# A change to a kernel

A Trainium2 kernel in raw Bass. Each change is traced through the code before it is run; then its result is given, and at the end why.

## The inputs

From the reference program:

~~~python
D_MODEL = 1024
BATCH = 1
SEQ = 512
DEPTH = 1
FOX_HEADS = 4
FOX_HEAD_DIM = D_MODEL // 16
RET_HEADS = 4
RET_HEAD_DIM = D_MODEL // 16
GDN_HEADS = 4
GDN_HEAD_DIM = D_MODEL // 8
FOX_WIDTH = FOX_HEADS * FOX_HEAD_DIM
RET_WIDTH = RET_HEADS * RET_HEAD_DIM
GDN_WIDTH = GDN_HEADS * GDN_HEAD_DIM
D_MIX = FOX_WIDTH + RET_WIDTH + GDN_WIDTH
Q_BLOCK = 128
RET_CHUNK = 128
GDN_CHUNK = 64
CONV_WIDTH = 4
RET_ANGLE_BASE = 10000.0
N_GROUPS = 4
EXPERTS_PER_GROUP = 8
TOP_K_EXPERTS = 2
EXPERT_FF = D_MODEL // 4
NORM_EPS = 1e-6
IN_SPLITS = (FOX_WIDTH, FOX_WIDTH, FOX_WIDTH, FOX_HEADS,
             RET_WIDTH, RET_WIDTH, RET_WIDTH, RET_WIDTH,
             GDN_WIDTH, GDN_WIDTH, GDN_WIDTH, GDN_WIDTH, GDN_HEADS, GDN_HEADS)
D_IN = sum(IN_SPLITS)
kernel_name = "hybrid_fox_retnet_gdn_hmoe"
F32 = jnp.float32
~~~

The reference program's inputs, by name, type and shape:

~~~text
x: float32 [1, 512, 1024]
norm1_w: float32 [1, 1024]
w_in: float32 [1, 1024, 3852]
fox_forget_bias: float32 [1, 4]
gdn_conv_w: float32 [1, 4, 1536]
gdn_a_log: float32 [1, 4]
gdn_dt_bias: float32 [1, 4]
gdn_norm_w: float32 [1, 128]
w_out: float32 [1, 1024, 1024]
norm2_w: float32 [1, 1024]
router_group_w: float32 [1, 1024, 4]
router_group_b: float32 [1, 4]
router_expert_w: float32 [1, 1024, 32]
router_expert_b: float32 [1, 4, 8]
expert_w1: float32 [1, 4, 8, 1024, 256]
expert_w3: float32 [1, 4, 8, 1024, 256]
expert_w2: float32 [1, 4, 8, 256, 1024]
final_norm_w: float32 [1024]
~~~

## The kernel

This version passes the check below. Parts that the changes do not touch are left out, as marked.

~~~python
from contextlib import ExitStack
import math
import numpy as np
import concourse.bass as bass
from concourse import mybir
F32 = mybir.dt.float32
F32R = mybir.dt.float32r
BF16 = mybir.dt.bfloat16
I32 = mybir.dt.int32
U32 = mybir.dt.uint32
ACT = mybir.ActivationFunctionType
ALU = mybir.AluOpType
AX_X = mybir.AxisListType.X
P = 128
D = 1024
S = 512
T = S // P
KC = D // P
# ... lines 19 to 28 left out
PAIRS = NE // 2
# ... lines 30 to 47 left out
OUTB = [(0, 512), (512, 256), (768, 256)]
# ... lines 49 to 220 left out
def build(nc, consts, x, turned, lead, w_in, foxb, alog, dtb, gnw, w_out, n2w, rgw, rgb, rew, reb,
          ew1, ew3, ew2, fnw, out):
    KB = 1024
# ... lines 224 to 234 left out
    with ExitStack() as ctx:
        def at(name, shape, offset, dt=F32):
            return nc.alloc_sbuf_tensor_at(name, shape, dt, offset=BASE + offset)
        def sem(name):
            return ctx.enter_context(nc.semaphore(name))
# ... lines 240 to 245 left out
        tri, ident, strict = const("tri"), const("ident"), const("strict")
# ... lines 247 to 355 left out
        pb = [ctx.enter_context(nc.psum_tensor(f"bank{i}", [P, 512], F32)) for i in range(8)]
        full = [sem(f"full{i}") for i in range(8)]
        free = [sem(f"free{i}") for i in range(8)]
        s_const = sem("s_const"); s_const2 = sem("s_const2"); s_lead = sem("s_lead"); s_xt = [sem(f"s_xt{i}") for i in range(4)]; s_par = sem("s_par")
        s_x = [sem(f"s_x{i}") for i in range(2)]
        raw_full = [sem(f"raw_full{i}") for i in range(3)]
        whi_done = sem("whi_done"); wlo_done = sem("wlo_done"); half_used = sem("half_used")
        ssx_done = sem("ssx_done"); first_low = sem("first_low"); xlo_done = sem("xlo_done"); tok_scaled = sem("tok_scaled"); ssx_dve = sem("ssx_dve"); hhi_done = sem("hhi_done")
        act_self = sem("act_self"); dve_self = sem("dve_self"); pool_self = sem("pool_self")
        tap0_done = sem("tap0_done"); silu_done = sem("silu_done")
        z_in = sem("z_in"); gexp_in = sem("gexp_in"); gexp_done = sem("gexp_done"); gates_done = sem("gates_done")
        cum_done = sem("cum_done"); rows_done = sem("rows_done"); cexp_done = sem("cexp_done")
        vb_done = sem("vb_done"); s_bw = sem("s_bw"); s_cB = sem("s_cB"); s_gB = [sem(f"s_gB{t}") for t in range(T)]; xe_done = sem("xe_done")
        sq_done = sem("sq_done"); root_done = sem("root_done"); ss_read = sem("ss_read"); kt_done = sem("kt_done")
        d_raw = sem("d_raw"); d_exp = sem("d_exp"); og_done = sem("og_done"); or_done = sem("or_done"); ds_ready = sem("ds_ready")
        di_ready = sem("di_ready"); qg_ready = sem("qg_ready")
        uinit = sem("uinit")
        y_copied = sem("y_copied")
        rot_done = sem("rot_done")
        pe_ready = sem("pe_ready"); pf_ready = sem("pf_ready"); foxl_done = sem("foxl_done"); stg_ready = sem("stg_ready"); gsq_read = sem("gsq_read"); scores_read = sem("scores_read")
        zg_done = sem("zg_done"); sqr_done = sem("sqr_done"); ssr_done = sem("ssr_done"); rtr_done = sem("rtr_done")
        mixr_done = sem("mixr_done"); mixg_done = sem("mixg_done"); silu2_done = sem("silu2_done"); s_x2 = sem("s_x2in")
        s_out = sem("s_out")
        def psum(name):
            return pb[BANK[name][0]]
# ... lines 381 to 396 left out
        def vb4(name, r=slice(0, P)):
# ... lines 398 to 408 left out
        x2 = at("x2", [P, T, D], R3)
        W1_AT = [125 * KB, 93 * KB, 29 * KB, R3]
# ... lines 411 to 416 left out
        fnr = at("fnr", [KC, P], 177 * KB)
# ... lines 418 to 420 left out
        w1 = [at(f"w1_{i}", [P, 2, KC * FF], W1_AT[i]) for i in range(4)]
        w3 = [at(f"w3_{i}", [P, 2, KC * FF], W3_AT[i]) for i in range(4)]
        w2 = [at(f"w2_{i}", [P, 2, 2 * D], W2_AT[i]) for i in range(3)]
        xT = at("xT", [P, KC, P], 173 * KB)
        xg = [at(f"xg{i}", [P, D], R3 + (16 + 4 * i) * KB) for i in range(3)]
        oy = [at(f"oy{i}", [P, D], oy0 + 4 * i * KB) for i in range(2)]
# ... lines 427 to 438 left out
        TG = at("TG", [P, T, PAIRS, 4], R3 + 38 * KB)
        slot = at("slot", [P, PAIRS, 3], ix0 + 224 + 4 * PAIRS)
        Mb = at("Mb", [P, T * NE], R3 + 39 * KB, BF16)
        rankb = at("rankb", [P, P], R3 + 39 * KB + 256, BF16)
        onesb = at("onesb", [P, P], R3 + 39 * KB + 512, BF16)
# ... lines 444 to 449 stand in the diff
        r1 = lambda i: rtA[:, 656 + 4 * i:660 + 4 * i]
        gm, gmx, gsum, gp, _, _, mm1, e2, den, gate0, gate1, ss2, r2, ssf, rf = (r1(i) for i in range(15))
        ssp = rtA[:, 740:756]
        cmax = rtA[:, 720:721]
        npf = rtA[:, 721:722]
# ... lines 455 to 460 left out
        h2d = nc.dram_tensor("h2d", [S, D], F32, kind="Internal")
        yd = nc.dram_tensor("yd", [2 * S, D], F32, kind="Internal")
        w1v, w3v = (e.rearrange("q p (a n) -> q p a n", a=2) for e in (ew1, ew3))
        outv = out[0].rearrange("(t p) d -> t p d", p=P)
        s_rw = sem("s_rw"); ss2_done = sem("ss2_done"); s_h2d = sem("s_h2d")
        rf_done = sem("rf_done"); one_set = sem("one_set"); pass_done = sem("pass_done"); rw_ready = sem("rw_ready"); ssp_done = sem("ssp_done"); ssp_sum = sem("ssp_sum"); r2_done = sem("r2_done")
        rexp_in = sem("rexp_in"); rexp_done = sem("rexp_done")
        m_done = sem("m_done"); route_done = sem("route_done")
        slots_freed = sem("slots_freed")
        w1_full = [sem(f"w1_full{i}") for i in range(4)]
# ... lines 471 to 479 stand in the diff
        FNB = (1, 2)
        LAST = [(0, 3), (4, 7), (5, 6), (0, 3)]
        acc_done = sem("acc_done")
        ssf_done = sem("ssf_done"); fin_done = sem("fin_done")
        def third(p, u):
            return p * (6 if u % 3 == 0 else 5) + u // 3
        def passes(e, unit, start):
            start(0)
            e.wait_ge(route_done, 1)
            n = e.value_load(npi[0:1, 0:1], min_val=1, max_val=S // CAP)
            with e.Fori(0, n) as p:
                for u in range(PAIRS):
                    unit(p, u)
                e.sem_inc(pass_done, 1)
                with e.If(p + 1 < n):
                    start(p + 1)
            return n
# ... lines 497 to 500 left out
        def _(sp):
            def tokens(t):
                sp.dma_start(X0[:, t, :], x[0, t * P:(t + 1) * P, :]).then_inc(s_x[t // 2], 16)
            def turned_tokens(i):
                sp.dma_start(xt0[:, 2 * i:2 * i + 2, :].rearrange("p c n -> p (c n)"),
                             turned[:, 2 * i * S:(2 * i + 2) * S]).then_inc(s_xt[i], 16)
# ... lines 507 to 528 left out
            for dst, src in ((PDT[:, :], dtb[0:1, :].broadcast_to([P, 4])),
                             (PAL[:, :], alog[0:1, :].broadcast_to([P, 4])),
                             (PFB[:, :], foxb[0:1, :].broadcast_to([P, 4])),
                             (PRB[:, 0:NG], rgb[0:1, :].broadcast_to([P, NG])),
                             (PRB[:, NG:], reb.rearrange("a g e -> a (g e)").broadcast_to([P, NE])),
                             (PGN[:, :], gnw[0:1, :].broadcast_to([P, P]))):
# ... lines 535 to 540 left out
            def keys_in():
                for h in range(NH):
                    sp.dma_start(cB8[:, h, :].rearrange("p (t n) -> p t n", t=T),
                                 cbd.ap()[0:1].rearrange("o (t h) p -> o h t p", h=NH)[:, h].broadcast_to([P, T, P])
                                 ).then_inc(s_cB, 16)
            def rows_in(t):
                sp.dma_start(gB[t], cbd.ap()[1:2, NH * t:NH * (t + 1), :].rearrange("o (a b) n -> o a b n", a=2).broadcast_to([P, 2, 2, P])
                             ).then_inc(s_gB[t], 16)
            sp.wait_ge(zero_set, 1)
            for g in range(5, GR_IN + 4):
# ... lines 551 to 561 left out
                if 5 <= g < 13:
                    sp.dma_start(yd.ap().rearrange("(a p) d -> a p d", p=P)[g - 5], zt[:, :]).then_inc(s_zero, 16)
# ... lines 564 to 569 left out
            def load_w2(u):
                if u == PAIRS - 1:
                    sp.dma_start(w2[u % 3][:, 0, :], ew2[u][:, 0:2 * D]).then_inc(w2_half, 16)
                    sp.dma_start(w2[u % 3][:, 1, :], ew2[u][:, 2 * D:]).then_inc(w2_full[u % 3], 16)
# ... lines 574 to 589 left out
            sp.dma_start(n2p[:, :], n2w[0].rearrange("(c p) -> p c", p=P),
                         allow_slow_non_contiguous=True).then_inc(s_rw, 16)
            sp.dma_start(rw[:, :, 0:NG], rgw[0].rearrange("(c p) g -> p c g", p=P)).then_inc(s_rw, 16)
            sp.dma_start(rw[:, :, NG:], rew[0].rearrange("(c p) g -> p c g", p=P)).then_inc(s_rw, 16)
# ... lines 594 to 602 left out
            for n in range(NOUT):
# ... lines 604 to 609 left out
                cs = slice(OUTB[n][0], sum(OUTB[n]))
                sp.dma_start(h2d.ap().rearrange("(t p) d -> p t d", p=P)[:, :, cs], x2[:, :, cs]).then_inc(s_h2d, 16)
# ... lines 612 to 616 left out
            sp.wait_ge(ssp_done, 1)
            wait_read(sp, ("hTl",))
            wait_read(sp, ("hT", KC - 2))
            wait_read(sp, ("hT", KC - 1))
            sp.wait_ge(rows_half, 1)
# ... lines 622 to 628 stand in the diff
                for u in range(PAIRS - 3):
                    U = p * PAIRS + u
                    if u < 4:
                        sp.wait_ge(gate_full, U + 2)
                        load_w1(u + 4)
                        sp.wait_ge(up_full, U + 2)
# ... lines 635 to 637 left out
                    if 4 <= u < PAIRS - 4:
# ... lines 639 to 641 left out
                        else:
                            h = slice(0, HK * FF)
                            sp.dma_start(w3[3][:, :, h], w3v[PAIRS - 1][:, :, h]).then_inc(w3_half, 16)
                            h = slice(HK * FF, KC * FF)
# ... lines 646 to 648 left out
                    for u in range(4):
                        load_w1(u)
                        load_w3(u)
                    for u in range(3):
                        load_w2(u)
# ... lines 654 to 664 stand in the diff
        @block.tensor
        def _(pe):
            order = {0: list(ORDER_A), 1: list(ORDER_B)}
            def begin(name):
                b, n = BANK[name]
# ... lines 670 to 672 left out
                return pb[b]
            def end(ins, name):
                ins.then_inc(full[BANK[name][0]], 1)
            def granule(g, ready=None, between=None, tiles=range(T)):
# ... lines 677 to 680 left out
                for b in tiles if kind == "n" else range(2):
# ... lines 682 to 685 left out
                    for c, kc in enumerate(chunks):
                        if g in (4, 5) and b == 0:
                            pe.wait_ge(xlo_done, KC + kc + 1)
                        if kind == "n":
                            tk = slice(b * P, (b + 1) * P)
# ... lines 691 to 693 left out
                        else:
                            ch = slice(b * P, (b + 1) * P)
# ... lines 696 to 698 left out
                        for i, (l, r) in enumerate(terms):
# ... lines 700 to 707 left out
            def early_granule(g):
# ... lines 709 to 715 left out
                for c, kc in enumerate(chunks):
# ... lines 717 to 719 left out
                    for b in range(T):
                        tk = slice(b * P, (b + 1) * P)
                        for i, (l, r) in enumerate(((hHi0[:, kc, tk], hi[:, c, :]), (hHi0[:, kc, tk], lo[:, c, :]),
# ... lines 723 to 973 left out
            idb = ident.bitcast(BF16)
            def keep_running(n):
                for _ in range(n):
                    pe.matmul(pb[3][:, 0:256], idb[:, 0:P], idb[:, 0:256], start=True, stop=True)
# ... lines 978 to 981 left out
            for t in range(T):
# ... lines 983 to 985 left out
                if t < T - 1:
                    pe.matmul(ps[:, (t + 1) * NE:T * NE], onesb[:, :],
                              Mb[:, t * NE:(t + 1) * NE].unsqueeze(1).broadcast_to([P, T - 1 - t, NE]),
# ... lines 989 to 994 left out
            def first_rows(tiles):
                for t in tiles:
                    for c in range(KC):
                        m = pe.matmul(pb[1 + c // 4][:, (c % 4) * P:(c % 4 + 1) * P], x2[:, t, c * P:(c + 1) * P],
                                      sel[:, t, :, :], start=(t == 0 and c % 4 == 0), stop=(t == T - 1), skip_group_check=True)
                return m
            def columns(rows, q, at, a, b):
                for t in range(T):
                    m = pe.matmul(pb[0][:, at + a:at + b], rows[:, t, :, :], TG[:, t, q:q + 1, a:b], start=(t == 0), stop=(t == T - 1),
# ... lines 1004 to 1009 left out
            def turn(U, s, use):
                pe.wait_ge(gathered[s], use * 16 + 16)
                pe.wait_ge(xt_ready, 2 * U + 2)
                for c in range(KC):
                    m = pe.transpose(pb[1 + c // 4][:, (c % 4) * P:(c % 4 + 1) * P], xg[s][:, c * P:(c + 1) * P], ident)
                m.then_inc(xt_full, 1)
            def start(p):
                if isinstance(p, int):
                    pe.wait_ge(sel_ready, 1)
                    pe.wait_ge(xt_ready, 2)
# ... lines 1020 to 1023 left out
                    first_rows((2, 3)).then_inc(xt_full, 1)
# ... lines 1025 to 1032 left out
            def norm_rows(chunks):
                for c in chunks:
                    m = pe.matmul(pb[FNB[c // HK]][:, (c % HK) * P:(c % HK + 1) * P],
                                  ident[0:KC, c:c + 1].broadcast_to([KC, P]), fnr[:, :], start=True, stop=True,
                                  skip_group_check=True)
                return m
            def unit(p, u):
# ... lines 1040 to 1042 left out
                if u == 3:
                    pe.wait_ge(w1_half, 16)
                pe.wait_ge(xt_ready, 2 * U + 4)
                if u == PAIRS - 1:
                    pe.wait_ge(idx_ready, U + 2)
# ... lines 1048 to 1055 stand in the diff
                    for e in range(2):
                        r = slice(e * CAP, (e + 1) * CAP)
                        m = pe.matmul(pb[3][r, 0:FF], xT[:, c, r], w1[u % 4][:, e, c * FF:(c + 1) * FF],
                                      start=(c == 0), stop=(c == KC - 1), skip_group_check=True)
                m.then_inc(gate_full, 1)
# ... lines 1061 to 1067 left out
                for c in range(KC):
                    if u == PAIRS - 1 and c == HK:
                        pe.wait_ge(w3_full[3], (p * 4 + 3) * 16 + 16)
                    for e in range(2):
                        r = slice(e * CAP, (e + 1) * CAP)
                        m = pe.matmul(pb[7][r, 0:FF], xT[:, c, r], w3[u % 4][:, e, c * FF:(c + 1) * FF],
                                      start=(c == 0), stop=(c == KC - 1), skip_group_check=True)
# ... lines 1075 to 1080 stand in the diff
                    m = pe.transpose(pb[4][:, c * P:(c + 1) * P], hid[:, c, :], ident)
# ... lines 1082 to 1087 stand in the diff
                else:
                    pe.wait_ge(w2_half, p * 16 + 16)
                pe.wait_ge(oyA, U + 1)
                pe.wait_ge(oyB, U + 1)
                for n in range(2):
# ... lines 1093 to 1095 left out
                    for c in range(2):
                        for e in range(2):
                            r = slice(e * CAP, (e + 1) * CAP)
                            m = pe.matmul(pb[5 + n][r, :], hidT[:, c, r],
# ... lines 1100 to 1102 left out
            n = passes(pe, unit, start)
            for t in range(T):
                for i, b in enumerate(LAST[t]):
                    if t == 0:
                        pe.wait_ge((oyA, oyB)[i], n * PAIRS + 1)
                    if t == T - 1 and i == 0:
                        pe.wait_ge(acc_done, 1)
                    m = pe.matmul(pb[b][:, :], selT[:, t * P:(t + 1) * P], oy[1][:, i * 512:(i + 1) * 512], start=True, stop=t < 2)
# ... lines 1111 to 1120 stand in the diff
                used = PART_DONE[g - 2]
                if isinstance(used, int):
                    e.wait_ge(half_used, used)
                else:
                    wait_full(e, used)
            e.activation(high_of(g), raw_of(g), ACT.Copy).then_inc(whi_done, 1)
        @block.scalar
        def _(act):
            cnt = [0]
            def link(ins):
                cnt[0] += 1
                ins.then_inc(act_self, 1)
                act.wait_ge(act_self, cnt[0])
# ... lines 1134 to 1139 left out
            def high_part(c):
                act.wait_ge(s_xt[c // 2], 16)
                act.activation(hHi0[:, c, :], xt0[:, c, :], ACT.Copy, scale=n1p[:, c:c + 1]).then_inc(hhi_done, 1)
            def scaled_high(c):
                act.wait_ge(tok_scaled, c + 1)
                act.activation(hHi[:, c, :], xt0[:, c, :], ACT.Copy, scale=n1p[:, c:c + 1]).then_inc(hhi_done, 1)
# ... lines 1146 to 1156 left out
            act.activation(ssx, ssx, ACT.Sqrt, scale=1.0 / D, bias=epsm[:, :]).then_inc(ssx_done, 1)
            weight_high(act, 3)
            act.wait_ge(ssx_done, 2)
            def evac(n):
                kind, what, _, w = GROUPS[n]
                if kind == "n":
                    for t in range(T):
# ... lines 1164 to 1166 left out
                        cp = lambda dst, src: act.activation(dst, src, ACT.Copy, scale=rx[:, t:t + 1] if n < 2 else 1.0)
# ... lines 1168 to 1170 left out
                        elif what == "zb":
                            cp(mix[:, t, GW + 260:D], ps[:, 0:252])
# ... lines 1173 to 1183 left out
                    act.sem_inc(y_copied, 1) if what not in ("zb", "za", "rg") else act.sem_inc(z_in, 1)
                elif what in ("fq", "fk"):
                    for b in range(2):
                        name = ("y", n, b)
                        wait_full(act, name)
                        release(act.activation((fqT if what == "fq" else fkT)[:, b, :], psum(name)[:, :], ACT.Copy), name)
                    act.wait_ge(free[BANK[name][0]], BANK[name][1] + 1)
                    act.sem_inc(y_copied, 1)
                else:
                    for b in range(2):
# ... lines 1194 to 1199 left out
                        act.activation(cacc[i % 2][:, :], psum(name)[:, :], ACT.Copy,
# ... lines 1201 to 1217 left out
            def task(k):
# ... lines 1219 to 1245 left out
                elif k[0] == "silu":
                    act.wait_ge(z_in, 3)
                    act.activation(mix[:, :, 256:D], mix[:, :, 256:D], ACT.Silu).then_inc(silu2_done, 1)
# ... lines 1249 to 1289 left out
            for k in range(KSTEPS):
# ... lines 1291 to 1310 left out
                if k in RT:
                    name = ("rB", RT[k])
                    wait_full(act, name)
                    release(act.activation(oret[:, :, RT[k] * P:(RT[k] + 1) * P],
                                           psum(name)[:, :].rearrange("p (t n) -> p t n", t=T), ACT.Copy), name)
                if 1 <= k <= NFOX:
                    pr, t = FOX[k - 1]
                    for i in range(2):
# ... lines 1319 to 1322 left out
                        j = act.activation(PT[(k - 1) % 2][i][:, 0:t + 1, :],
                                           psum(name)[:, 0:(t + 1) * P].rearrange("p (j n) -> p j n", n=P), ACT.Copy)
# ... lines 1325 to 1332 left out
                if k >= 2:
# ... lines 1334 to 1336 left out
                    act.activation(hHi[:, pr, t * P:(t + 1) * P], psum(name)[:, 0:P], ACT.Copy)
                    release(act.activation(foxF[:, k - 2, :], psum(name)[:, 0:P], ACT.Copy), name)
            for q, chunks in enumerate(QUARTERS[1:]):
                for c in chunks:
# ... lines 1341 to 1344 left out
                    act.activation(hHi[:, c, :], psum(name)[:, :], ACT.Copy).then_inc(hhi_done, 1)
                weight_high(act, GR_IN + 2 + q)
            weight_high(act, GR_IN + 5)
            def squares_and_columns(n):
                for t in range(T):
# ... lines 1350 to 1353 left out
                    if n == NOUT - 1 and t == T - 2:
                        name = ("hT", KC - 2)
                        wait_full(act, name)
                        release(act.activation(x2T[:, KC - 2, 0:3 * P], psum(name)[:, 0:3 * P], ACT.Copy), name)
                if n == NOUT - 1:
                    act.sem_inc(ssp_done, 1)
                for c in () if n == NOUT - 1 else out_chunks(n):
                    name = ("hT", c)
                    wait_full(act, name)
                    release(act.activation(x2T[:, c, :], psum(name)[:, :], ACT.Copy), name)
# ... lines 1364 to 1371 left out
            act.activation(ss2, ss2, ACT.Sqrt, scale=1.0 / D, bias=eps).then_inc(ss2_done, 1)
# ... lines 1373 to 1377 left out
            def turned(U):
                act.wait_ge(xt_full, U + 2)
                act.wait_ge(up_full, U + 1)
                for c in range(HK):
                    m = act.activation(xT[:, c, :], pb[1][:, c * P:(c + 1) * P], ACT.Copy, scale=n2p[:, c:c + 1])
                m.then_inc(xt_ready, 1)
            def unit(p, u):
                U, s = p * PAIRS + u, u % 3
                act.wait_ge(gate_full, U + 2)
                if u == 0:
                    act.wait_ge(idx_ready, U + 3)
                act.activation(sa[:, :], pb[3][:, 0:FF], ACT.Silu, scale=slot[:, u, 0:1]).then_inc(sa_ready, 1)
                if u == PAIRS - 1:
                    act.wait_ge(selt_full, p + 1)
                    act.activation(selT[:, :], pb[0][:, :], ACT.Copy)
                act.wait_ge(ht_full, U + 2)
# ... lines 1394 to 1401 stand in the diff
                act.wait_ge(ssf_done, 2 * t + 1)
                act.activation(ssf[:, t:t + 1], ssf[:, t:t + 1], ACT.Sqrt, scale=1.0 / D, bias=eps).then_inc(ssf_done, 1)
        @block.gpsimd
        def _(pool):
            cnt = [0]
            def link(ins):
                cnt[0] += 1
                ins.then_inc(pool_self, 1)
                pool.wait_ge(pool_self, cnt[0])
# ... lines 1411 to 1413 left out
            def bc(m):
                return m.unsqueeze(1).broadcast_to([P, NH, P])
            pool.wait_ge(whi_done, 1)
            hc = slice(HK // 2, HK)
# ... lines 1418 to 1420 left out
            def task(k):
                if k[0] == "prep":
                    t = k[1]
                    i = t % 2
                    tk = slice(t * P, (t + 1) * P)
# ... lines 1426 to 1440 left out
            def rotary(r, n):
# ... lines 1442 to 1444 left out
                co = cosT.unsqueeze(2).broadcast_to([P, T, NH, 32])
                si = sinT.unsqueeze(2).broadcast_to([P, T, NH, 32])
# ... lines 1447 to 1466 left out
            for t in range(T):
                m4 = mix[:, t, GW:D].rearrange("p (h n) -> p h n", h=NH)
                j = pool.tensor_tensor(m4, m4, bc(PGN[:, :]), ALU.mult)
            j.then_inc(zg_done, 1)
            def by_heads(t):
                m4 = mix[:, t, GW:D].rearrange("p (h n) -> p h n", h=NH)
                pool.tensor_tensor(m4, m4, kbg[:, t, :, :], ALU.mult).then_inc(og_done, 1)
            def decayed_state(n):
                wait_read(pool, ("Sp", n - 1))
                decay = egl[:, 4 * n:4 * n + 4].unsqueeze(2).broadcast_to([P, NH, P])
                pool.tensor_tensor(Stg[:, :, :], St[:, :, :], decay, ALU.mult).then_inc(stg_ready, 1)
            for k in range(KSTEPS):
# ... lines 1479 to 1492 left out
                if k >= 2:
                    pr, t = FOX[k - 2]
                    tk = slice(t * P, (t + 1) * P)
# ... lines 1496 to 1502 left out
            for g in range(GR_IN, GR - 2):
                weight_low(g + 2)
                if g == GR_IN + 2:
                    pool.wait_ge(s_rw, 48)
                    pool.tensor_tensor(rw[:, :, :], rw[:, :, :], n2p[:, :].unsqueeze(2).broadcast_to([P, KC, NG + NE]),
                                       ALU.mult).then_inc(rw_ready, 1)
            pool.wait_ge(wlo_done, GR)
            for k in range(2):
                pool.dma_start(oy[k][:, 0:KC], fnw.rearrange("(p c) -> p c", c=KC)).then_inc(scattered[k], 16)
# ... lines 1512 to 1525 stand in the diff
            def unit(p, u):
                U, s = p * PAIRS + u, u % 3
                if u < PAIRS - 1:
                    scatter(U, u % 2)
                if u + 3 < PAIRS:
# ... lines 1531 to 1535 left out
                else:
                    scatter(p * PAIRS - 1, 1)
                    for k in range(2):
                        gather(p * PAIRS + k, k)
                gather(p * PAIRS + 2, 2)
# ... lines 1541 to 1547 stand in the diff
            def link(ins):
                cnt[0] += 1
                ins.then_inc(dve_self, 1)
                dve.wait_ge(dve_self, cnt[0])
            def v4(name):
# ... lines 1553 to 1558 left out
            for one_ahead in (idx_full, idx_ready, xt_full, xt_ready, xt_ready, gate_full, sa_ready, up_full, hid_ready, ht_full, ht_ready, oyA, oyB):
                dve.sem_inc(one_ahead, 1)
            dve.wait_ge(whi_done, 1)
            hc = slice(0, HK // 2)
# ... lines 1563 to 1568 left out
            for t in (1, 3):
# ... lines 1570 to 1573 left out
                dve.sem_inc(ssx_dve, 1)
# ... lines 1575 to 1609 left out
            def gates():
# ... lines 1611 to 1613 left out
                dtv = PDT[:, :].unsqueeze(1).broadcast_to([P, T, 4])
                fbv = PFB[:, :].unsqueeze(1).broadcast_to([P, T, 4])
# ... lines 1616 to 1640 left out
            def task(k):
# ... lines 1642 to 1645 left out
                elif k[0] == "gcum":
# ... lines 1647 to 1653 left out
                    dve.sem_inc(cum_done, 1)
                elif k[0] == "vt":
# ... lines 1656 to 1659 left out
                    dve.sem_inc(vb_done, 1)
# ... lines 1661 to 1665 left out
                elif k[0] == "ssT":
# ... lines 1667 to 1670 left out
                    dve.sem_inc(ss_read, 1)
# ... lines 1672 to 1680 left out
                elif k[0] == "ktv":
# ... lines 1682 to 1690 left out
                    dve.sem_inc(kt_done, 1)
# ... lines 1692 to 1698 left out
                elif k[0] == "prep":
# ... lines 1700 to 1719 left out
                    dve.tensor_tensor(Uc[i], Yc[i], id64.unsqueeze(1).broadcast_to([P, NH, HB]), ALU.add).then_inc(uinit, 1)
# ... lines 1721 to 1748 left out
            def gate_step(i):
                m = mix[:, :, GW + i * 2 * P:GW + (i + 1) * 2 * P].rearrange("p t (h n) -> p t h n", h=2)
                norm = rn.rearrange("p (t h) -> p t h", t=T)[:, :, 2 * i:2 * i + 2]
                dve.tensor_tensor(m, m, norm.unsqueeze(3).broadcast_to([P, T, 2, P]), ALU.mult).then_inc(mixg_done, 2)
# ... lines 1753 to 1758 left out
            for k in range(KSTEPS):
# ... lines 1760 to 1789 left out
                if k in RS:
# ... lines 1791 to 1799 left out
                    if k == max(RS):
                        wait_read(dve, name)
                        dve.sem_inc(scores_read, 1)
# ... lines 1803 to 1830 left out
            def retention_step():
                m = mix[:, :, 256:GW].rearrange("p t (h n) -> p t h n", h=NH)
                norm = ssx4.rearrange("p (t h) -> p t h", t=T)
                dve.tensor_tensor(m, m, norm.unsqueeze(3).broadcast_to([P, T, NH, HD]), ALU.mult).then_inc(mixr_done, 1)
# ... lines 1835 to 1840 left out
            dve.sem_inc(slots_freed, 1)
# ... lines 1842 to 1859 left out
            dve.sem_inc(slots_freed, 2)
# ... lines 1861 to 1948 left out
            def one_hots(U, q, rows=sel):
# ... lines 1950 to 1953 left out
                if TURNED[q]:
                    it = order.unsqueeze(1).broadcast_to([P, T, CAP])
                    for e in range(2):
                        ev = r4[:, :, 1 - e, q:q + 1]
                        j = dve.tensor_tensor(rows[:, :, e, :], it, ev.broadcast_to([P, T, CAP]), ALU.is_equal)
                else:
                    it = order.unsqueeze(1).broadcast_to([P, 2 * T, CAP]).rearrange("p (t e) n -> p t e n", t=T)
                    ev = r4[:, :, :, q:q + 1]
                    j = dve.tensor_tensor(rows[:, :, :, :], it, ev.broadcast_to([P, T, 2, CAP]), ALU.is_equal)
                j.then_inc(sel_ready, 1)
            def token_numbers(q, s, at, step, turned):
                link2(dve.tensor_scalar(emp[:, :], pb[0][:, at:at + 1], 0.0, 4.0 * 2 * S, ALU.is_equal, ALU.mult), step + 1)
                link2(dve.scalar_tensor_tensor(out=col(dsts, q), in0=pb[0][:, at:at + 1], scalar=-1.0, in1=emp[:, :],
                                               op0=ALU.add, op1=ALU.add), step + 2)
                dve.wait_ge(xt_full, turned + 1)
                dve.tensor_scalar(tok_i[s][:, :], col(dsts, q), (S - 1) | (4 * S), None, ALU.bitwise_and).then_inc(idx_ready, 1)
            def entries(U, q, s, turned):
                dve.wait_ge(idx_full, U + 2)
                dve.tensor_copy(slot[:, q, 0:3], pb[0][:, 1:4])
                token_numbers(q, s, 0, U * 2, turned)
            def turned(U):
                dve.wait_ge(xt_full, U + 2)
                dve.wait_ge(up_full, U + 1)
                dve.tensor_tensor(xT[:, 4:8, :], pb[2][:, :].rearrange("p (c n) -> p c n", n=P),
                                  n2p[:, 4:8].unsqueeze(2).broadcast_to([P, HK, P]), ALU.mult).then_inc(xt_ready, 1)
            def link2(ins, n):
                ins.then_inc(loop_self, 1)
                dve.wait_ge(loop_self, n)
            def unit(p, u):
                U, s = p * PAIRS + u, u % 3
                dve.wait_ge(sa_ready, U + 2)
                dve.wait_ge(up_full, U + 2)
                dve.wait_ge(ht_full, U + 1)
                v = lambda a: a.rearrange("q (p c) -> q p c", c=2)
                dve.scalar_tensor_tensor(out=hid[:, :, :].rearrange("q c p -> q p c"), in0=v(pb[7][:, 0:FF]),
                                         scalar=slot[:, u, 1:2], in1=v(sa[:, :]), op0=ALU.mult,
                                         op1=ALU.mult).then_inc(hid_ready, 1)
                if u + 1 < PAIRS:
                    turned(U + 1)
# ... lines 1993 to 2001 left out
                dve.wait_ge(scattered[o], (p * 8 + u // 2) * 16 + 16)
                dve.tensor_copy(dst_i[o][:, :], dsts[:, u:u + 1])
                for i, done in enumerate((oyA, oyB)):
# ... lines 2005 to 2008 left out
                    cs = slice(i * 512, (i + 1) * 512)
                    dve.scalar_tensor_tensor(out=oy[o][:, cs], in0=xg[s][:, cs], scalar=slot[:, u, 2:3], in1=pb[5 + i][:, :],
                                             op0=ALU.mult, op1=ALU.add).then_inc(done, 1)
            def start(p):
                if isinstance(p, int):
# ... lines 2014 to 2022 left out
                    turned(0)
                    dve.wait_ge(idx_full, 3)
                    dve.tensor_copy(slot[:, 0:2, 0:3], pb[0][:, 0:8].rearrange("p (k n) -> p k n", k=2)[:, :, 1:4])
                    token_numbers(0, 0, 0, 2, 0)
                else:
                    dve.tensor_scalar(rank, rank, -float(CAP), None, ALU.add).then_inc(next_rank, 1)
                    dve.wait_ge(next_rank, p)
                    for k in range(2):
                        one_hots(p * PAIRS + k, k)
                        entries(p * PAIRS + k, k, k, p * PAIRS)
                    turned(p * PAIRS)
                one_hots(p * PAIRS + 2, 2)
# ... lines 2035 to 2062 stand in the diff
_OUTS = [((1, S, D), "float32")]
def kernel(**inputs):
    import numpy as _np
    import concourse.bacc as _bacc
    from concourse import mybir as _mybir
# ... lines 2068 to 2072 left out
    laid = {"turned": _np.asarray(inputs["x"])[0].T.reshape(KC, P, S).transpose(1, 0, 2).reshape(P, KC * S),
            "lead": _np.concatenate([_np.asarray(inputs["norm1_w"])[0].reshape(KC, P).T,
                                     _np.asarray(inputs["gdn_conv_w"])[0].reshape(4, 12, P).transpose(2, 0, 1).reshape(P, 48)], 1)}
    for name in _INS:
# ... lines 2077 to 2082 left out
        if name == "expert_w2":
            a = a.reshape(NE, P, 2, 2, D // 2)[_np.array(HALVES)].transpose(0, 2, 4, 1, 3, 5).reshape(PAIRS, P, 4 * D)
# ... lines 2085 to 2087 left out
    for i, (shape, dtype) in enumerate(_OUTS):
# ... lines 2089 to 2093 left out
~~~

## The check

Each version is built for the chip and then run in the instruction-level simulator with its race detector on. The run must end, and the outputs must be finite and agree with the reference within bounds. A version can fail by a data race, a semaphore race, a deadlock, NaN or inf, wrong values, a read of memory that it has not written, or a refusal by the build. The simulator fills memory that was never written with NaN and refuses most reads of bytes that still belong to an earlier tile. The race detector takes semaphore waits and drains, with what follows from them, as order. Queue order serves between TensorE's matmuls and transposes, except in the row-tile case below; on another engine it does not order a compute instruction's write after an earlier compute instruction's read, whatever the distance. It also counts as data races, when nothing orders them, two engines on one PSUM bank and 32-partition quadrant, reads included; two matmuls from different row tiles of one tiling mode into one bank and quadrant; and two Pool instructions in which different Q7 cores both read or both write the same 16 partitions, the cores being counted from each operand's start partition. A wait on an engine's compute instruction covers its earlier compute instructions. Most reads of SBUF or PSUM bytes last written under another tensor's name are refused, padding included.

## Change 1, to the kernel above

~~~diff
--- before.py
+++ after.py
@@ -444,6 +444,7 @@
         yt = [at(f"yt{i}", [P, 2, D], W1_AT[2] + 8 * KB * i) for i in range(T)]
         jk = at("jk", [P, D], W1_AT[0])
         selT = at("selT", [P, S], W1_AT[0] + 4 * KB)
+        fnb = at("fnb", [P, D], W1_AT[0] + 8 * KB)
         zt = at("zt", [P, D], R3 + 32 * KB)
         rv4 = lambda a, n, w: (rtA if n == 0 else rtB)[:, a:a + T * w].rearrange("p (t n) -> p t n", t=T)
         Wt, rank, oh1, oh2, LG = rv4(0, 0, NE), rv4(128, 0, NE), rv4(256, 0, NE), rv4(384, 0, NE), rv4(512, 0, NG + NE)
@@ -471,9 +472,10 @@
         w3_full = [sem(f"w3_full{i}") for i in range(4)]
         w2_full = [sem(f"w2_full{i}") for i in range(3)]
         sel_ready = sem("sel_ready"); idx_full = sem("idx_full"); idx_ready = sem("idx_ready"); gathered = [sem(f"gathered{i}") for i in range(3)]
-        xt_full = sem("xt_full"); xt_ready = sem("xt_ready"); up_full = sem("up_full"); gate_full = sem("gate_full"); sa_ready = sem("sa_ready"); loop_self = sem("loop_self"); next_rank = sem("next_rank"); pool_step = sem("pool_step")
+        xt_full = sem("xt_full"); xt_ready = sem("xt_ready"); up_full = sem("up_full"); gate_full = sem("gate_full"); sa_ready = sem("sa_ready"); loop_self = sem("loop_self"); next_rank = sem("next_rank");
         hid_ready = sem("hid_ready"); ht_full = sem("ht_full"); ht_ready = sem("ht_ready")
-        oyA = sem("oyA"); oyB = sem("oyB"); scattered = [sem(f"scattered{i}") for i in range(2)]; s_fn = sem("s_fn")
+        oyA = sem("oyA"); oyB = sem("oyB"); scattered = [sem(f"scattered{i}") for i in range(2)]
+        s_last = sem("s_last"); fin_pool = sem("fin_pool")
         s_y = [sem(f"s_y{t}") for t in range(T)]
         s_zero = sem("s_zero"); zero_set = sem("zero_set"); gw_ready = sem("gw_ready"); tok_ready = sem("tok_ready"); rows_half = sem("rows_half"); first_half = sem("first_half"); w3_half = sem("w3_half"); fn_full = sem("fn_full"); w1_half = sem("w1_half"); w2_half = sem("w2_half"); down_half = sem("down_half")
         selt_full = sem("selt_full"); last_full = sem("last_full"); yy_done = sem("yy_done")
@@ -622,7 +624,7 @@
             sp.dma_start(w1[3][:, 0, :], w1v[3][:, 0, :]).then_inc(w1_half, 16)
             sp.wait_ge(xt_full, 2)
             sp.dma_start(w1[3][:, 1, :], w1v[3][:, 1, :]).then_inc(w1_full[3], 16)
-            sp.dma_start(fnr[:, :], fnw.rearrange("(c p) -> c p", p=P)).then_inc(s_fn, 16)
+            sp.dma_start(fnr[:, :], fnw.rearrange("(c p) -> c p", p=P)).then_inc(s_rw, 16)
             sp.wait_ge(route_done, 1)
             n = sp.value_load(npi[0:1, 0:1], min_val=1, max_val=S // CAP)
             with sp.Fori(0, n) as p:
@@ -654,11 +656,14 @@
             sp.wait_ge(slots_freed, n * PAIRS + 1)
             sp.wait_ge(scattered[0], n * 128 + 16)
             sp.wait_ge(scattered[1], n * 128)
-            for t in range(T):
-                sp.dma_start(yt[t][:, :, :], yd.ap().rearrange("(k t p) d -> t p k d", k=2, p=P)[t]).then_inc(s_y[t], 16)
-            for t in range(T):
+            rows = yd.ap().rearrange("(k t p) d -> t p k d", k=2, p=P)
+            for t in range(T - 1):
+                sp.dma_start(yt[t][:, :, :], rows[t]).then_inc(s_y[t], 16)
+            sp.dma_start(yt[T - 1][:, :, 0:512], rows[T - 1][:, :, 0:512]).then_inc(s_y[T - 1], 16)
+            sp.dma_start(yt[T - 1][:, :, 512:D], rows[T - 1][:, :, 512:D]).then_inc(s_last, 16)
+            for t, done, count in ((0, fin_done, 0), (1, fin_pool, 0), (2, fin_done, 2), (3, fin_done, 4)):
                 for i in range(2):
-                    sp.wait_ge(fin_done, 2 * t + i + 1)
+                    sp.wait_ge(done, count + i + 1)
                     cs = slice(i * 512, (i + 1) * 512)
                     sp.dma_start(outv[t][:, cs], yt[t][:, 1, cs]).then_inc(s_out, 16)
             sp.wait_ge(s_out, 32 * T)
@@ -1048,8 +1053,8 @@
                     for t in range(T):
                         m = pe.transpose(pb[0][:, t * P:(t + 1) * P], sel[:, t, :, :].rearrange("p a n -> p (a n)"), ident)
                     m.then_inc(selt_full, 1)
-                    pe.wait_ge(s_fn, 16)
-                    norm_rows(range(KC)).then_inc(fn_full, 1)
+                    pe.wait_ge(s_rw, 64)
+                    norm_rows(range(0, 3))
                 pe.wait_ge(w1_full[u % 4], (p * 4 + u // 4) * 16 + 16)
                 pe.wait_ge(sa_ready, U + 1)
                 for c in range(KC):
@@ -1075,6 +1080,8 @@
                 m.then_inc(up_full, 1)
                 if u + 1 < PAIRS:
                     turn(U + 1, (u + 1) % 3, third(p, u + 1))
+                else:
+                    norm_rows(range(3, 6))
                 pe.wait_ge(hid_ready, U + 2)
                 pe.wait_ge(ht_ready, U + 1)
                 for c in range(2):
@@ -1082,6 +1089,8 @@
                 m.then_inc(ht_full, 1)
                 if u + 3 < PAIRS:
                     indices(U + 3, u + 3)
+                if u == PAIRS - 1:
+                    norm_rows(range(6, KC)).then_inc(fn_full, 1)
                 pe.wait_ge(ht_ready, U + 2)
                 if u < PAIRS - 1:
                     pe.wait_ge(w2_full[s], third(p, u) * 16 + 16)
@@ -1111,10 +1120,9 @@
                 if t < 2:
                     m.then_inc(last_full, 1)
             for t in (2, 3):
-                pe.wait_ge(s_y[t], 16)
-                for i, b in enumerate(LAST[t]):
-                    m = pe.matmul(pb[b][:, :], ident, yt[t][:, 1, i * 512:(i + 1) * 512], start=False, stop=True)
-                m.then_inc(last_full, 1)
+                for i, (b, landed) in enumerate(zip(LAST[t], (s_y[t], s_last if t == 3 else s_y[t]))):
+                    pe.wait_ge(landed, 16)
+                    pe.matmul(pb[b][:, :], ident, yt[t][:, 1, i * 512:(i + 1) * 512], start=False, stop=True).then_inc(last_full, 1)
         def weight_high(e, g):
             e.wait_ge(raw_full[g % 3], 16 * (g // 3 + 1))
             if g >= 2:
@@ -1394,8 +1402,11 @@
                 act.activation(hidT[:, :, :], pb[4][:, 0:2 * P].rearrange("p (c n) -> p c n", n=P), ACT.Copy).then_inc(ht_ready, 1)
                 if u + 1 < PAIRS:
                     turned(U + 1)
-            passes(act, unit, lambda p: turned(p * PAIRS))
+            n = passes(act, unit, lambda p: turned(p * PAIRS))
             act.activation(PDT[0:1, 0:1], eps[0:1, :], ACT.Sqrt)
+            act.wait_ge(fn_full, n)
+            for i, b in enumerate(FNB):
+                act.activation(fnb[:, i * 512:(i + 1) * 512], pb[b][:, :], ACT.Copy)
             for t in range(T):
                 act.wait_ge(acc_done, t + 1)
                 act.activation(jk[:, :], yt[t][:, 0, :], ACT.Square, accum_out=ssf[:, t:t + 1]).then_inc(ssf_done, 1)
@@ -1512,14 +1523,14 @@
             pool.wait_ge(s_h2d, 16 * NOUT)
             def gather(U, s, ready=2):
                 pool.wait_ge(idx_ready, U + ready)
-                pool.sem_inc(pool_step, 1)
+                pool.sem_inc(pool_self, 1)
                 pool.indirect_dma_start(xg[s][:, :], None, h2d.ap()[:, :],
                                         bass.IndirectOffsetOnAxis(ap=tok_i[s][:, 0:1].bitcast(U32), axis=0),
                                         bounds_check=S - 1, oob_is_err=False).then_inc(gathered[s], 16)
             def scatter(U, o):
                 pool.wait_ge(oyA, U + 2)
                 pool.wait_ge(oyB, U + 2)
-                pool.sem_inc(pool_step, 1)
+                pool.sem_inc(pool_self, 1)
                 pool.indirect_dma_start(yd.ap()[:, :],
                                         bass.IndirectOffsetOnAxis(ap=dst_i[o][:, 0:1].bitcast(U32), axis=0),
                                         oy[o][:, :], None, bounds_check=2 * S - 1, oob_is_err=False).then_inc(scattered[o], 16)
@@ -1541,7 +1552,16 @@
             n = passes(pool, unit, start)
             for t in (0, 1):
                 pool.wait_ge(s_y[t], 16)
-                pool.tensor_tensor(yt[t][:, 0, :], yt[t][:, 0, :], yt[t][:, 1, :], ALU.add).then_inc(yy_done, 1)
+                for i in range(2):
+                    cs = slice(i * 512, (i + 1) * 512)
+                    pool.tensor_tensor(yt[t][:, 0, cs], yt[t][:, 0, cs], yt[t][:, 1, cs], ALU.add).then_inc(yy_done, 1)
+            pool.wait_ge(ssf_done, 1)
+            pool.wait_ge(acc_done, 2)
+            link(pool.tensor_tensor(yt[1][:, 1, :], yt[1][:, 0, :], fnb[:, :], ALU.mult))
+            pool.wait_ge(rf_done, 2)
+            for i in range(2):
+                cs = slice(i * 512, (i + 1) * 512)
+                pool.tensor_tensor(yt[1][:, 1, cs], yt[1][:, 1, cs], rf[:, 1:2].broadcast_to([P, 512]), ALU.mult).then_inc(fin_pool, 1)
         @block.vector
         def _(dve):
             cnt = [0]
@@ -2035,28 +2055,33 @@
                 entries(p * PAIRS + 2, 2, 2, p * PAIRS)
                 one_hots(p * PAIRS + 3, 3)
             passes(dve, unit, start)
-            dve.wait_ge(fn_full, 1)
-            def finish(t):
+            def root(t):
                 dve.wait_ge(ssf_done, 2 * t + 2)
                 dve.reciprocal(rf[:, t:t + 1], ssf[:, t:t + 1]).then_inc(rf_done, 1)
+            def finish(t):
+                root(t)
                 dve.wait_ge(rf_done, t + 1)
                 for i, b in enumerate(FNB):
                     cs = slice(i * 512, (i + 1) * 512)
                     dve.scalar_tensor_tensor(out=yt[t][:, 1, cs], in0=yt[t][:, 0, cs], scalar=rf[:, t:t + 1], in1=pb[b][:, :],
                                              op0=ALU.mult, op1=ALU.mult).then_inc(fin_done, 1)
             for t in range(T):
-                if t < 2:
-                    dve.wait_ge(yy_done, t + 1)
-                else:
-                    dve.wait_ge(s_y[t], 16)
-                dve.wait_ge(last_full, t + 1)
                 for i, b in enumerate(LAST[t]):
+                    if t < 2:
+                        dve.wait_ge(yy_done, 2 * t + i + 1)
+                        dve.wait_ge(last_full, t + 1)
+                    else:
+                        dve.wait_ge(s_last if t == 3 and i else s_y[t], 16)
+                        dve.wait_ge(last_full, 2 * (t - 1) + i + 1)
                     cs = slice(i * 512, (i + 1) * 512)
                     j = dve.tensor_tensor(yt[t][:, 0, cs], pb[b][:, :], yt[t][:, 0, cs], ALU.add)
                 j.then_inc(acc_done, 1)
-                if t:
-                    finish(t - 1)
-            finish(T - 1)
+                if t == 1:
+                    finish(0)
+                if t == 2:
+                    root(1)
+            finish(2)
+            finish(3)
 _INS = ["x", "turned", "lead", "w_in", "fox_forget_bias", "gdn_a_log", "gdn_dt_bias", "gdn_norm_w", "w_out",
         "norm2_w", "router_group_w", "router_group_b", "router_expert_w", "router_expert_b",
         "expert_w1", "expert_w3", "expert_w2", "final_norm_w"]
~~~

### Trace

1. Hunks in order.
 - New `fnb` [P, D] at `W1_AT[0] + 8 * KB`.
 - `pool_step` and `s_fn` go; `s_last` and `fin_pool` come.
 - The `fnr` load now counts on `s_rw`.
 - SP tail: `yt[3]` is loaded in two halves, and stores wait on `fin_done` or `fin_pool`.
 - PE: `norm_rows` is split 0-2, 3-5, 6-7 in the last unit; `fn_full` follows the third part; `last_full` counts per half for t = 2, 3.
 - ACT: waits `fn_full` >= n, then copies banks 1 and 2 to `fnb`.
 - Pool: `gather` and `scatter` now do `pool.sem_inc(pool_self, 1)`; adds are by halves; token tile 1 is finished on Pool.
 - DVE: `root` is split from `finish`; waits are by halves.

2. Space for `fnb`. `W1_AT[0]` is 125 KB. `jk` takes 125 to 129, `selT` 129 to 131, `fnb` 133 to 137. `w1[0]` is 2 * 8 * 256 * 4 = 16 KB, 125 to 141. Could PE still read `w1[0]` when ACT writes `fnb`? ACT first waits `fn_full` >= n, an increment after the last unit's gate matmuls, so those reads are over. The SP loads into it are also past, since PE waited on them. The yt tiles start at 29 KB, 8 KB each, to 61 KB. No overlap.

3. `s_rw`. The three printed loads give 48 and `fnr` makes 64. Can `pool.wait_ge(s_rw, 48)` be met with `fnr`'s increments? SP issues `fnr` after `sp.wait_ge(xt_full, 2)`, which depends on routing and so on Pool's `rw_ready` product. The router lines are left out, but routing must use `rw`. `pe.wait_ge(s_rw, 64)` is the full total. Nothing is left open in the printed lines.

4. `norm_rows`. c = 0..3 goes to bank 1, c = 4..7 to bank 2. Parts: bank 1 columns 0:384; then bank 1 384:512 and bank 2 0:256; then bank 2 256:512. `start=True` clears bits, not data, so earlier columns stay. The previous readers of banks 1 and 2 are `turned` on ACT and DVE; `pe.wait_ge(xt_ready, 2 * U + 4)` covers both for this unit. The last unit runs no `turn`, so no transposes into banks 1 and 2 interleave. The three parts share the same rows of `ident` and stay in PE order.

5. `fn_full` rises once per pass, n in all. ACT waits n. DVE lost its own `fn_full` wait; does it read banks 1 and 2 unordered? `root(0)` waits `ssf_done` >= 2, raised by ACT's Sqrt, which comes after ACT's wait and both `fnb` copies. That also separates the ACT and DVE reads of banks 1 and 2.

6. DVE tail.
 - `yy_done`: t=0 waits 1, 2; t=1 waits 3, 4; Pool gives four.
 - `last_full`: 1, 2, then `2 * (t - 1) + i + 1` gives 3, 4 and 5, 6; PE gives 2 + 4 = 6.
 - t=3 waits `s_y[3]` for half 0 and `s_last` for half 1, which match the two loads.
 - The PE identity matmul of half 1 at t=3 waits `s_last` as well.
 - `rf_done`: roots run 0, 1, 2, 3, and `finish(2)` waits 3, `finish(3)` waits 4.
 - `root(1)` needs `ssf_done` 4, which needs `acc_done` 2, already raised. No cycle.

7. SP stores. `fin_done` comes from finishes 0, 2, 3: 1-2, 3-4, 5-6, matching bases 0, 2, 4. `fin_pool` 1, 2 serve t=1. Eight stores give 128 = 32 * T.

8. Writes of `yt[t][:, 1]`. For t=0 the Pool adds' reads are covered by `yy_done` 2. For t=2, 3 the PE reads are covered by `last_full`. For t=1 Pool itself writes: its adds read `yt[1][:, 1]`; DVE waited `yy_done` 4 before `acc_done` 2, which Pool waits. `pool.wait_ge(ssf_done, 1)` covers ACT's `fnb` copies. `yt[1][:, 0]` is only read by ACT and Pool afterwards. All operands are SBUF, legal for Pool.

9. Pool's own chain. `link(pool.tensor_tensor(yt[1][:, 1, :], ...))` writes, then `pool.tensor_tensor(yt[1][:, 1, cs], yt[1][:, 1, cs], rf...)` reads and rewrites those bytes. Does `link` hold the second? It is `cnt[0] += 1; ins.then_inc(pool_self, 1); pool.wait_ge(pool_self, cnt[0])`. Let N be the count after all earlier `link` calls; `pool_self` was N then. `gather` and `scatter` now each add 1 to `pool_self` without touching `cnt`. `start` prints a gather for slot 2 and others for 0 and 1, and `unit` scatters for every u < PAIRS - 1 (15 of 16 units). After one pass `pool_self` is far above N + 1. The last `link` waits for N + 1, so the wait passes at once, before its product has completed. With `pool_step` as the separate target the count would have been exact.

10. Does another wait cover it? `pool.wait_ge(rf_done, 2)` stands between. `root(1)` on DVE waits `ssf_done` 4, from ACT's Sqrt for t=1, which needs `acc_done` 2. None waits on the Pool product. The product takes 1024 two-input elements per lane, while `rf_done` 2 may even be reached beforehand. So a write and then a read and write of `yt[1][:, 1, :]` have no semaphore between them. The Trainium skill's GPSIMD page says completion gates only what waits on the instruction's semaphore and does not hold back the next Pool instruction. Its stale-read warning concerns partitions of a different core, and here each core keeps its own 16. The checker, though, takes waits and drains as order, and no effective one is present.

11. Could this be a semaphore race instead? All increments of `pool_self` are Pool's own, and the earlier linked ones were waited for. The N + 1 wait is met by an already issued `sem_inc`, deterministically; what fails is the data order it should give. A semaphore report is possible but less direct.

12. Forecast: banks, counts and stores close. The one fault is the stale threshold in the last `link`, present on every schedule because at least one pass runs. A data race on `yt[1][:, 1, :]` between consecutive Pool instructions is expected; the remaining doubt is whether the detector accepts Pool queue order for a read after a write.

Verdict before the run: it fails with a data race (chance of passing: 14 in 100).

### Result

The version failed with a data race.

~~~text
RaceCondition: Single-core race (core 0)
READ(yt1_193) without proper synchronization with prior op WRITE(yt1_193) which is Pool instruction #130, but this READ is only synchronized with Pool instructions through #129.
Prior Instruction I-6266 :  PL TensorTensor wait:S[acc_done]>=2 out=[dt.float32@yt1_193_set+1024:[[2048, 128], [1, 1024]]] in=[dt.float32@yt1_193_set:[[2048, 128], [1, 1024]], dt.float32@fnb_198_set:[[1024, 128], [1, 1024]]] op=AluOpType.mult  update:S[pool_self]++1
Current Instruction I-6269 :  PL TensorTensor wait:S[rf_done]>=2 out=[dt.float32@yt1_193_set+1024:[[2048, 128], [1, 512]]] in=[dt.float32@yt1_193_set+1024:[[2048, 128], [1, 512]], dt.float32@rtA_153_set+713:[[1024, 128], [0, 512]]] op=AluOpType.mult  update:S[fin_pool]++1
~~~

## Trying a fix

Step 9 found this: the WRITE is the linked product, Pool instruction #130, updating `pool_self`. The READ by the first `rf` half, which waits only `rf_done` >= 2, is ordered through #129. The product needs an exact count; `fin_pool`, otherwise untouched, supplies it without another semaphore.

~~~diff
--- before.py
+++ after.py
@@ -662,5 +662,5 @@
             sp.dma_start(yt[T - 1][:, :, 0:512], rows[T - 1][:, :, 0:512]).then_inc(s_y[T - 1], 16)
             sp.dma_start(yt[T - 1][:, :, 512:D], rows[T - 1][:, :, 512:D]).then_inc(s_last, 16)
-            for t, done, count in ((0, fin_done, 0), (1, fin_pool, 0), (2, fin_done, 2), (3, fin_done, 4)):
+            for t, done, count in ((0, fin_done, 0), (1, fin_pool, 1), (2, fin_done, 2), (3, fin_done, 4)):
                 for i in range(2):
                     sp.wait_ge(done, count + i + 1)
@@ -1558,5 +1558,6 @@
             pool.wait_ge(ssf_done, 1)
             pool.wait_ge(acc_done, 2)
-            link(pool.tensor_tensor(yt[1][:, 1, :], yt[1][:, 0, :], fnb[:, :], ALU.mult))
+            pool.tensor_tensor(yt[1][:, 1, :], yt[1][:, 0, :], fnb[:, :], ALU.mult).then_inc(fin_pool, 1)
+            pool.wait_ge(fin_pool, 1)
             pool.wait_ge(rf_done, 2)
             for i in range(2):
~~~

Only the product can raise `fin_pool` to 1, so Pool's wait orders it before both halves. The halves then raise it to 2 and 3, and the shifted base makes SP wait for those values before the stores of tile 1. No semaphore or memory is added. No printed `link` follows a gather any more. The remaining risk is a later fault in the halved tail or the stores that the first race hid; the printed counts close. Chance of passing: 88 in 100.

The patched version passed the check.

The run confirms that Pool's wait on `fin_pool` and SP's shifted base satisfy the check; the version was not run on a chip. The patch cures the fault and gives up no part of the change. The try calls `fin_pool` "otherwise untouched", but both halves raise it and SP's stores wait on it. `gather` and `scatter` still raise `pool_self`, so a `link` added after them would again pass early. Restoring `pool_step` would mend that.

## Why change 1 failed

The rule that decides the case is the check's own: waits and drains count as order, and Pool queue order does not serve for this read after a write. A counting helper gives that order only where no increment outside its count can make up the value before the counted ones arrive; one ordered after the wait, or after the increments that the wait counted, does no harm. Before the change, gathers and scatters raised `pool_step`, so `pool_self` matched `cnt`, and no product of this kind stood in the tail.

Chip harm is unclear. Both operands start at the same partition, so each core rereads its own share; the GPSIMD page's measured stale read concerns a different core's partitions, and the simulator run does not show what a chip would do in the same-core case.

The trace in hindsight. The forecast was right, by the right cause, and step 9 decided it. Recounting the failing version agrees: `yy_done` 4, `last_full` 6, `fin_done` 6, `fin_pool` 2, and 8 stores for 128; in the patched version `fin_pool` reaches 3. The result settles step 12's doubt, since the detector does not take Pool queue order for a read after a write here, and step 11's: a data race was reported, not a semaphore race. Step 3 rested partly on left-out router lines; the patched version, with that wait unchanged, passed.

To carry over. When a change raises a semaphore that a counting helper such as `link` also uses, check that every increment which can land before one of the helper's waits is met is in the helper's own count, or is ordered after the increments that the wait counts; any other can let that wait pass before its instruction completes.
